# A change to a kernel

A Trainium2 kernel in raw Bass. Each change is traced through the code before it is run; then its result is given, and at the end why.

## The inputs

From the reference program:

~~~python
D_MODEL = 2048
BATCH = 1
SEQ = 256
DEPTH = 2
N_A_LAYERS = DEPTH // 2
N_B_LAYERS = DEPTH - N_A_LAYERS
SSM_WIDTH = D_MODEL // 2
SSM_GROUP = 16
SSM_GROUPS = SSM_WIDTH // SSM_GROUP
SSM_STATE = 64
DT_MIN = 0.001
DT_MAX = 0.1
N_HEADS = 16
HEAD_DIM = 128
N_KV_HEADS = 4
HEADS_PER_KV = N_HEADS // N_KV_HEADS
ATTN_WIDTH = N_HEADS * HEAD_DIM
KV_WIDTH = N_KV_HEADS * HEAD_DIM
N_BRANCH = 3
CMP_BLOCK = 32
CMP_STRIDE = 16
SEL_BLOCK = 64
N_SELECT = 16
WINDOW = 512
Q_BLOCK = 64
B_IN_WIDTH = ATTN_WIDTH * (1 + N_BRANCH) + N_BRANCH * N_HEADS
LN_EPS = 1e-5
DEEPNORM_ALPHA = (2 * DEPTH) ** 0.25
DEEPNORM_BETA = (8 * DEPTH) ** -0.25
MASK_VALUE = -1e30
FORCE_SCORE = 1e6
N_RET_HEADS = D_MODEL // (2 * HEAD_DIM)
N_NA_HEADS = D_MODEL // (2 * HEAD_DIM)
N_DIFF_HEADS = D_MODEL // (2 * HEAD_DIM)
N_X_HEADS = 4
X_HEAD_DIM = 128
N_MEM = 256
GRID_W = 64
NA_WIN_ROWS = 8
NA_WIN_COLS = 16
RET_CHUNK = 128
ATTN_BLOCK = 128
FFN_HIDDEN = -((-8 * D_MODEL) // (3 * 256)) * 256
def setup_inputs(seed=0):
    out = dict(first_inputs(seed))
    for name, value in second_inputs(seed + 1).items():
        if name != "x":
            out[name + "_2"] = value
    return out
def setup_inputs(seed=0):
    import zlib
    import numpy as np
    out = dict(_drawn_inputs(seed))
    spreads = {}
    factors = {'a_lam_re': 64.0,
     'a_lam_im': 48.056,
     'a_log_dt': 50.376,
     'a_b_re': 64.0,
     'a_b_im': 64.0,
     'a_c_re': 64.0,
     'a_c_im': 64.0,
     'a_b_glu': 8.0,
     'cmp_pos_k': 8.0,
     'cmp_pos_v': 8.0,
     'norm_xattn_g_2': 8.0,
     'norm_mem_g_2': 8.0,
     'norm_ffn_g_2': 2.766,
     'ret_out_g_2': 5.851,
     'na_q_g_2': 8.0,
     'na_k_g_2': 8.0,
     'na_rpb_2': 3.428,
     'diff_q_g_2': 7.781,
     'diff_k_g_2': 5.177,
     'lambda_k2_2': 3.317,
     'diff_out_g_2': 5.717,
     'xq_g_2': 8.0,
     'xk_g_2': 8.0}
    for name, (base, spread) in spreads.items():
        noise = np.random.default_rng([zlib.crc32(name.encode()), seed]).standard_normal(out[name].shape)
        drawn = base * np.exp(spread * noise) if base else spread * noise
        out[name] = jnp.asarray(drawn.astype(out[name].dtype))
    for name, factor in factors.items():
        out[name] = (out[name] * factor).astype(out[name].dtype)
    return out
~~~

## The kernel

This version passes the check below. Parts that the changes do not touch are left out, as marked.

~~~python
import math
from itertools import chain as join
from contextlib import ExitStack, contextmanager
import numpy as np
import concourse.bass as bass
from concourse import mybir
F32 = mybir.dt.float32
F32R = mybir.dt.float32r
ALU = mybir.AluOpType
ACT = mybir.ActivationFunctionType
AX_X = mybir.AxisListType.X
P = 128
D = 2048
T = 256
MT = T // P
FT = D // P
SLOTS = 4
SPLIT_SLOTS = 2
SLOT = 2048
HALF = SLOT // 2
COLS = 512
SSM_TILES = 8
STATES = 64
GROUP = 16
NH = 16
DH = 128
KVH = 4
BLOCK, STRIDE = 32, 16
NCMP = (T - BLOCK) // STRIDE + 1
BRANCHES = 3
NGATE = BRANCHES * NH
H8 = 8
GRID = 64
ROWS = T // GRID
WIN_R, WIN_C = 8, 16
RPB_R, RPB_C = 2 * WIN_R - 1, 2 * WIN_C - 1
XH = 4
# ... lines 38 to 40 left out
DEPTH = 2
ALPHA = (2 * DEPTH) ** 0.25
LN_EPS, RMS_EPS = 1e-5, 1e-6
SCALE = DH ** -0.5
NEG = -1e30
# ... lines 46 to 65 left out
def alternate(steps, blocks=None, counts=()):
    for k, _ in enumerate(steps):
        for _ in range(counts[k] if k < len(counts) else 0):
            next(blocks)
# ... lines 70 to 74 left out
        self.eng, self.sem, self.n = eng, sem, 0
# ... lines 76 to 81 left out
    def __init__(self, plan, src, kt, cols, blocks, chunks, style, iters=1, hidden=False):
        self.src, self.kt, self.cols, self.blocks, self.style = src, kt, cols, blocks, style
        self.iters, self.body, self.hidden = iters, chunks // iters, hidden
        self.block0, self.chunk0 = plan["blocks"], plan["chunks"]
# ... lines 86 to 100 left out
        self.block0, self.blocks = plan["blocks"], blocks
        plan["blocks"] += blocks
def program(nc, a, out):
    ctx = ExitStack()
    with ctx:
        def sb(name, *shape, dt=F32):
            return ctx.enter_context(nc.sbuf_tensor(name, list(shape), dt))
        def ps(name, *shape):
            return ctx.enter_context(nc.psum_tensor(name, list(shape), F32))
        def sem(name):
            return ctx.enter_context(nc.semaphore(name))
        ring = sb("ring", P, SLOTS, SLOT)
        xtok = sb("xtok", P, MT, D)
        wH = sb("wH", P, SPLIT_SLOTS, SLOT, dt=F32R)
        wL = sb("wL", P, SPLIT_SLOTS, SLOT, dt=F32R)
        actH = sb("actH", P, FT, T, dt=F32R)
        actL = sb("actL", P, FT, T, dt=F32R)
        with ExitStack() as over:
# ... lines 119 to 124 stand in the diff
        score = sb("score", P, 2, 512)
        probT = sb("probT", P, 2, 512)
        ident = sb("ident", P, P)
        flip = sb("flip", P, P)
        mean_of = sb("mean_of", P, P)
        causal = sb("causal", P, MT, T)
# ... lines 131 to 144 left out
        consts = sb("consts", P, 5)
# ... lines 146 to 151 left out
        kcmpT = sb("kcmpT", P, KVH, NCMP)
# ... lines 153 to 158 stand in the diff
        root = sb("root", P, MT)
        rstd = sb("rstd", P, MT)
        head_rms = sb("head_rms", P, 2, 4)
        neg_max = sb("neg_max", P, 2, MT)
# ... lines 163 to 166 left out
        psA = ps("psA", P, 2, 512)
        psB = ps("psB", P, 512)
        psC = ps("psC", P, 512)
# ... lines 170 to 178 left out
        hs = area(10752, MT, D)
        rowsA, rowsB, rowsC = area(8192, P), area(8320, P), area(8448, P)[0:64, :]
        uT, zT5, glT = (area(2048 * k, 8, T) for k in range(3))
        gT = uT
# ... lines 183 to 198 left out
        gate_w = area(8704, FT, NGATE)
        oT = area(10752, NH, T)
        rqT, rkT, rgT = (area(2048 * k, H8, T) for k in range(3))
        rv = area(6144, MT, H8 * DH)
        nqT, nkT, nv = area(12288, H8, T), rkT, rv
        table = area(8192, H8, 2 * T)
        dqT, dkT = area(0, NH, T), area(4096, NH, T)
        dv = area(8192, MT, D)
        xqT = area(0, XH, T)
        xoT = area(1024, XH, T)
        silu_g, hid_f = ffn_tmp[:, 0, :, :], ffn_tmp[:, 1, :, :]
        A_RE, A_IM, A_DT, A_D, A_BGLU = 0, 32, 64, 96, 104
# ... lines 211 to 213 left out
        landed = [sem(f"weights_landed_{s}") for s in range(SLOTS)]
        blocks_done = sem("weight_blocks_done")
        drained = [sem(f"chunks_drained_{p}") for p in range(2)]
        x_landed = [sem(f"x_landed_{k}") for k in range(2)]
        mem_landed, consts_landed = sem("mem_landed"), sem("consts_landed")
        ldt_landed, b_landed, ln_landed = sem("ldt_landed"), sem("b_landed"), sem("ln_landed")
        pad_landed, pad_stored, bias_landed = sem("pad_landed"), sem("pad_stored"), sem("bias_landed")
        masks_made, causal_made, lags_made = sem("masks_made"), sem("causal_made"), sem("lags_made")
        ident_made = sem("ident_made")
        pool_step, dve_step, act_step = sem("pool_step"), sem("dve_step"), sem("act_step")
        cols_turned, cols_copied = sem("cols_turned"), sem("cols_copied")
# ... lines 225 to 231 left out
        h_made, l_made = sem("weight_highs_made"), sem("weight_lows_made")
        act_h, act_l = sem("activation_highs_made"), sem("activation_lows_made")
# ... lines 234 to 239 left out
        probs_ready, probs_turned, probT_ready, o_ready, o_used = (
            sem("probs_ready"), sem("probs_turned"), sem("probT_ready"), sem("o_ready"), sem("o_used"))
        branch_summed = sem("branch_summed")
        s5_dt, s5_exp, s5_frac0, s5_trig0 = sem("s5_dt"), sem("s5_theta"), sem("s5_frac0"), sem("s5_trig0")
        bbar_ready, c_signed = sem("s5_bbar_ready"), sem("s5_c_signed")
# ... lines 245 to 249 left out
        pos_ready, cmp_sum, cmp_bias_ready, cmp_hid_ready, cmp_out, cmp_ready = (
# ... lines 251 to 256 stand in the diff
            sem("lam_ready"))
# ... lines 258 to 263 left out
        plan = {"blocks": 0, "chunks": 0}
# ... lines 265 to 267 left out
        def feat(w, first, tiles, iters=1):
# ... lines 269 to 273 left out
        def tok(w, first, chunks, blocks, iters=1, k0=0, hidden=False):
# ... lines 275 to 280 left out
        kv_mem = [(feat(a["w_xkv_2"][l], 0, XH), tok(a["w_xkv_2"][l], 1, 1, 4)) for l in range(DEPTH)]
        glu_at = columns(a["a_w_glu"][0], 8, 2 * P)
        s5_glu = Dense(plan, lambda i, c, b: glu_at(c), 8, 2 * P, 1, 4, "feat")
        s5_out = tok(a["a_w_out"][0], 0, 4, 2, 2)
        kv_cmp = [feat(a["kv_w"], 4 * k, KVH) for k in range(2)]
        cmp_w1 = [Loose(plan, 2) for _ in range(2)]
# ... lines 287 to 320 left out
        def attn(q, k, K, v, mode, bias=None, gate=None, first=True, last=True, halves=1, **more):
# ... lines 322 to 324 left out
        for hh in range(2):
            nsa.append([])
            for r in range(BRANCHES):
                part = []
                for h8 in range(NH // 2):
# ... lines 330 to 332 left out
                    if r == 0:
                        u = attn(qT[:, h8, :], kcmpT[:, g, :], NCMP, lambda t, o, g=g: vcmp[:, g, :], "bias",
                                 cmp_mask[:, :, :], gate)
                    else:
# ... lines 337 to 343 stand in the diff
                    part.append(u)
# ... lines 345 to 359 left out
        for part in (*nsa[0], *nsa[1], na, xat[0], dif, xat[1]):
# ... lines 361 to 375 left out
        for part in (norm_mem, norm_ret, norm_na, norm_x[0], norm_c, norm_do, norm_x[1]):
# ... lines 377 to 379 left out
        TURN_X, TURN_MEM, TURN_LN1, TURN_MIX, TURN_XA, TURN_FFN = 0, (1, 2), 3, (4, 7), (5, 8), (6, 9)
        RMS_MEM, LN1, LN2, RMS_MIX, RMS_XA, RMS_FFN = 0, 1, 2, (3, 6), (4, 7), (5, 8)
# ... lines 382 to 387 left out
            return mem_banks[n % 2] if n // 8 in TURN_MEM else turn_banks[n % IN_FLIGHT]
# ... lines 389 to 397 stand in the diff
        def await_chunk(eng, ph, c):
            eng.wait_ge(drained[ph.pair(c)], (ph.chunk0 + c) // 2 + 1)
        def await_turn(eng, call):
            eng.wait_ge(turned_l, FT * (call + 1))
        def drain_chunk(eng, ph, i, c, fn):
            eng.wait_ge(blocks_done, ph.blocks_before(i, c, ph.blocks))
            first = 2 * ph.pair(c)
# ... lines 405 to 415 stand in the diff
# ... lines 416 to 442 left out
        def _(sp):
            sp.dma_start(ldt2[64:96, :], a["a_log_dt"][0].rearrange("(j h) -> j h", h=2)).then_inc(ldt_landed, 16)
# ... lines 445 to 450 stand in the diff
                sp.dma_start(dst, src).then_inc(landed[slot], 16)
# ... lines 452 to 501 left out
        def _(pool):
# ... lines 503 to 562 left out
            pool.engine_nop().then_inc(masks_made, 1)
            pool.wait_ge(pad_landed, 16)
            pool.dma_start(rpb_dram, rpb_pad[:, :]).then_inc(pad_stored, 16)
# ... lines 566 to 572 stand in the diff
                for h in range(2):
                    rows_b = wide_bc[:, 0:2, :].rearrange("p s (j h c) -> p s j h c", h=2, c=GROUP)[:, :, :, h, :]
                    pool.tensor_scalar(
                        rows_b, bbar[:, :, 4 * GROUP * i:4 * GROUP * (i + 1)].rearrange("p s (j c) -> p s j c", c=GROUP),
                        state_half[:, h:h + 1], None, ALU.mult).then_inc(z_written, 1)
                    pool.tensor_scalar(
                        wide_bc[:, 2:4, STATES * h:STATES * (h + 1)], c_raw[:, :, STATES * i:STATES * (i + 1)],
                        group_half[:, h:h + 1], None, ALU.mult).then_inc(z_written, 1)
            def phase(q):
                i, j = s5_pair(q)
                sin, cos = s5_sin[q % 2], s5_cos[q % 2]
                if q >= 2:
                    pool.wait_ge(h_ready, 4 * (q - 1))
                for k in range(2):
                    chain.add(pool.tensor_scalar(cos[:, k, :], time_row, ssm[:, 3, 4 * i + j + k:4 * i + j + k + 1],
                                                 None, ALU.mult))
                chain.settle()
                chain.add(pool.tensor_scalar(sin, cos, ROUND, None, ALU.add))
                chain.settle()
# ... lines 592 to 600 stand in the diff
# ... lines 601 to 612 left out
# ... lines 613 to 620 stand in the diff
# ... lines 621 to 647 left out
        def _(pe):
# ... lines 649 to 651 left out
            def turn_steps(call, src, rms=None):
                for k in range(FT // 2):
# ... lines 654 to 662 left out
                    for f in range(2):
                        for m in range(MT):
                            ins = pe.transpose(bank[:, (f * MT + m) * P:(f * MT + m + 1) * P],
                                               src[:, m, (2 * k + f) * P:(2 * k + f + 1) * P], ident[:, :])
                    ins.then_inc(turned, 1)
# ... lines 668 to 674 stand in the diff
                pe.wait_ge(l_made, ph.blocks_before(i, c, b) * 2 + 2)
# ... lines 676 to 704 left out
            def block_steps(ph, turn_call=None):
                for i in range(ph.iters):
                    for c in range(ph.body):
                        for b in range(ph.blocks):
                            one_block(ph, i, c, b, turn_call if i == 0 else None)
                            yield
# ... lines 711 to 739 left out
            def attend(part):
                for t in range(len(part) + 3):
                    if t < len(part):
                        u = part[t]
                        n = u["n"]
                        if "scores_after" in u:
# ... lines 746 to 754 stand in the diff
                        u = part[t - 1]
                        n, K = u["n"], u["K"]
# ... lines 757 to 768 stand in the diff
                        n, K = u["n"], u["K"]
# ... lines 770 to 774 left out
                        kts = -(-K // P)
# ... lines 776 to 783 stand in the diff
# ... lines 784 to 800 left out
            def s5_turn(i):
                pe.wait_ge(z_written, 4 * (i + 1))
                if i >= 1:
                    pe.wait_ge(z_copied, i)
                for z in range(4):
                    ins = pe.transpose(psB[:, z * P:(z + 1) * P], wide_bc[:, z, :], ident[:, :])
                ins.then_inc(z_turned, 1)
            def s5_inputs(q):
                i, j = s5_pair(q)
                pe.wait_ge(z_copied, i + 1)
                if q >= 1:
                    pe.wait_ge(bu_read, 4 * q)
                for s in range(2):
                    for k in range(2):
                        rows_ = slice(32 * (j + k), 32 * (j + k + 1))
                        ins = pe.matmul(psA[:, k, s * T:(s + 1) * T], turned_bc[i % 2][rows_, s, :],
                                        uT[rows_, i, :], start=True, stop=True)
                ins.then_inc(bu_ready, 1)
            def s5_outputs(q):
# ... lines 820 to 823 left out
                for part in range(4):
                    for k in range(2):
                        rows_ = slice(32 * (j + k), 32 * (j + k + 1))
                        ins = pe.matmul(psC[rows_, (i % 2) * T:(i % 2 + 1) * T], turned_bc[i % 2][:, 2 + part // 2, rows_],
# ... lines 828 to 837 stand in the diff
                        s5_outputs(q - 1)
                    if q + 1 < HALVES:
                        s5_inputs(q + 1)
                    if q % 2 == 0 and q // 2 + 1 < SSM_TILES:
                        s5_turn(q // 2 + 1)
                    yield
            def mem_turn(l):
                if l == 1:
                    await_chunk(pe, kv_mem[0][1], 0)
# ... lines 847 to 857 stand in the diff
# ... lines 858 to 861 left out
            await_chunks(pe, kv_cmp[1])
            pe.wait_ge(pos_ready, 4)
# ... lines 864 to 886 stand in the diff
# ... lines 887 to 968 left out
        def _(act):
# ... lines 970 to 974 left out
            def rms_rows(call, src):
                root_of_mean_square(call, 0)
                act.wait_ge(rstd_ready, call + 1)
                for k in range(2):
                    cols = slice(k * D // 2, (k + 1) * D // 2)
                    act.activation(hs[:, 1, cols], src[:, 1, cols], ACT.Identity, scale=rstd[:, 1:2])\
                        .then_inc(scaled[1], 1)
            def turn_out(call, gain=None):
                for _ in turn_steps(call, gain):
                    pass
            def turn_steps(call, gain=None):
                for n in range(8 * call, 8 * call + 8):
                    act.wait_ge(turned, n + 1)
                    for f in range(2):
# ... lines 989 to 991 left out
                        act.activation(actH[:, k, :], bank, ACT.Identity, scale=scale).then_inc(turned_h, 1)
# ... lines 993 to 1003 stand in the diff
                if first >= SPLIT_SLOTS:
                    act.wait_ge(blocks_done, number - (SPLIT_SLOTS - 1))
                for k in range(2):
                    cols = slice(k * HALF, (k + 1) * HALF)
                    act.copy(wH[:, split_slot, cols], ring[:, slot, cols]).then_inc(h_made, 1)
            def split_at(n):
# ... lines 1010 to 1016 stand in the diff
                    drain_chunk(act, ph, i, c, fn)
# ... lines 1018 to 1022 left out
            def block_steps(ph, fn=None):
                for i in range(ph.iters):
                    for c in range(ph.body):
                        for b in range(ph.blocks):
                            one_block(ph, i, c, b, fn)
                            yield
# ... lines 1029 to 1050 left out
            def attend(part):
                for t in range(len(part) + 3):
                    if t < len(part):
# ... lines 1054 to 1061 stand in the diff
                    yield
                    if 0 <= t - 1 < len(part):
                        u = part[t - 1]
                        n, K = u["n"], u["K"]
                        act.wait_ge(probs_turned, n + 1)
# ... lines 1067 to 1073 stand in the diff
            turn_out(TURN_X)
            def small_numbers():
                act.wait_ge(cols_turned, 1)
                act.copy(colsA[:, :], psA[:, 0, 0:P]).then_inc(cols_copied, 1)
                act.copy(colsB[:, :], psA[:, 1, 0:P]).then_inc(cols_copied, 1)
# ... lines 1079 to 1092 left out
                act.wait_ge(s5_frac0, 1)
                act.activation(ssm[:, 4, :], ssm[:, 3, :], ACT.Sin, scale=TURN).then_inc(s5_trig0, 1)
                chain.add(act.activation(ssm[:, 5, :], ssm[:, 3, :], ACT.Abs))
# ... lines 1096 to 1105 stand in the diff
                act.activation(sin, cos, ACT.Sin, scale=TURN).then_inc(trig_ready, 1)
                chain.add(act.activation(cos, cos, ACT.Abs))
                chain.settle()
                act.activation(cos, cos, ACT.Sin, scale=-TURN, bias=consts[:, 2:3]).then_inc(trig_ready, 1)
            def s5_turned(i):
                act.wait_ge(z_turned, i + 1)
                act.copy(turned_bc[i % 2], psB[:, :].rearrange("p (a b) -> p a b", a=4)).then_inc(z_copied, 1)
            def s5_gelu(k):
                act.wait_ge(y_summed, SSM_TILES // 2 * (k + 1))
# ... lines 1115 to 1148 stand in the diff
                    ins = act.activation(glT[:, ft, :], src[:, f, :], ACT.Sigmoid,
                                         bias=colsA[:, A_BGLU + ft:A_BGLU + ft + 1])
                    if f == 0:
                        chain.add(ins)
# ... lines 1153 to 1166 stand in the diff
                               bias=cmp_bias[:, s:s + 1]).then_inc(cmp_hid_ready, 1)
            dense(kv[0])
            act.wait_ge(gate_sum, 1)
            act.activation(gates[:, :, :], psB[:, 0:MT * NGATE].rearrange("p (m n) -> p m n", m=MT),
                           ACT.Sigmoid).then_inc(gate_ready, 1)
# ... lines 1172 to 1263 left out
        def _(dve):
# ... lines 1265 to 1288 left out
            def rms_rows(call, src):
                mean_squares(call, src, False)
                for k in range(2):
                    cols = slice(k * D // 2, (k + 1) * D // 2)
                    dve.tensor_scalar(hs[:, 0, cols], src[:, 0, cols], rstd[:, 0:1], None, ALU.mult)\
                        .then_inc(scaled[0], 1)
# ... lines 1295 to 1316 left out
            def turn_out(call, gain=None):
                for _ in turn_steps(call, gain):
                    pass
            def turn_steps(call, gain=None):
                for n in range(8 * call, 8 * call + 8):
                    dve.wait_ge(turned_h, 2 * n + 2)
                    for f in range(2):
# ... lines 1324 to 1326 left out
                        dve.scalar_tensor_tensor(out=actL[:, k, :], in0=bank, scalar=scale,
                                                 in1=actH[:, k, :].bitcast(F32), op0=ALU.mult,
                                                 op1=ALU.subtract).then_inc(turned_l, 1)
# ... lines 1330 to 1341 stand in the diff
                    dve.wait_ge(h_made, number * 2 + (k + 1))
                    dve.tensor_tensor(wL[:, split_slot, cols], ring[:, slot, cols],
# ... lines 1344 to 1350 stand in the diff
                    if then is not None:
# ... lines 1352 to 1357 left out
            def block_steps(ph, fn=None):
                for i in range(ph.iters):
                    for c in range(ph.body):
                        for b in range(ph.blocks):
                            one_block(ph, i, c, b, fn)
                            yield
# ... lines 1364 to 1396 left out
            def attend(part):
                for t in range(len(part) + 3):
                    if 0 <= t - 1 < len(part):
# ... lines 1400 to 1407 left out
                        chain.settle()
# ... lines 1409 to 1416 stand in the diff
                        src = psA[:, n % 2, :].rearrange("p (m k) -> p m k", m=MT)[:, :, 0:K]
                        s = score[:, n % 2, :].rearrange("p (m k) -> p m k", m=MT)[:, :, 0:K]
# ... lines 1419 to 1425 stand in the diff
                            ins = dve.scalar_tensor_tensor(out=s, in0=later[:, :, :], scalar=-u["bias"] / SCALE,
                                                           in1=src, op0=ALU.mult, op1=ALU.add)
                        else:
# ... lines 1429 to 1435 stand in the diff
                            ins = dve.tensor_scalar(neg_max[:, n % 2, :], neg_max[:, n % 2, :], SCALE, None,
# ... lines 1437 to 1447 left out
                            ins = dve.tensor_copy(u["to"], psC[:, :].rearrange("p (o t) -> p o t", o=2))
                        else:
                            ins = dve.tensor_copy(u["to"], psC[:, 0:T])
# ... lines 1451 to 1473 left out
            def keep(ph, dst):
# ... lines 1475 to 1486 stand in the diff
# ... lines 1487 to 1491 left out
            def small_numbers():
# ... lines 1493 to 1533 left out
# ... lines 1534 to 1550 stand in the diff
                def wide(v):
                    return v.rearrange("p (j c) -> p j c", c=GROUP)
                dve.wait_ge(b_landed, 64)
                br, bi = wide(b_raw[:, 0, :]), wide(b_raw[:, 1, :])
                for k, (x, y, op) in enumerate(((br, bi, ALU.subtract), (bi, br, ALU.add))):
                    chain.add(dve.tensor_tensor(wide(bbar[:, k, :]), x, per_state(V(12)), ALU.mult))
                    chain.add(dve.tensor_tensor(wide(bbar_t), y, per_state(V(13)), ALU.mult))
                    chain.settle()
# ... lines 1559 to 1571 stand in the diff
                                         in1=psC[:, (i % 2) * T:(i % 2 + 1) * T], op0=ALU.mult, op1=ALU.add)\
                    .then_inc(y_summed, 1)
            def s5_steps():
                for q in range(HALVES):
# ... lines 1576 to 1606 left out
# ... lines 1607 to 1616 stand in the diff
                x = glT[:, 2 * c:2 * c + 2, :]
                await_chunk(dve, s5_glu, c)
# ... lines 1619 to 1631 left out
            for s, x in enumerate((kcT, vcT)):
                dve.memset(x[:, KVH, BLOCK:T], 0.0).then_inc(pos_ready, 1)
# ... lines 1634 to 1643 stand in the diff
                    .then_inc(cmp_bias_ready, 1)
            keep(kv[0], ksT)
            dve.wait_ge(gate_ready, 1)
            for m in range(MT):
                dve.tensor_scalar(gates[:, m, 0:NH], gates[:, m, 0:NH], row_ok[:, m:m + 1], None, ALU.mult)\
# ... lines 1649 to 1789 left out
~~~

## The check

Each version is built for the chip and then run in the instruction-level simulator with its race detector on. The run must end, and the outputs must be finite and agree with the reference within bounds. A version can fail by a data race, a semaphore race, a deadlock, NaN or inf, wrong values, a read of memory that it has not written, or a refusal by the build. The simulator fills memory that was never written with NaN and refuses most reads of bytes that still belong to an earlier tile. The race detector takes semaphore waits and drains, with what follows from them, as order. Queue order serves between TensorE's matmuls and transposes, except in the row-tile case below; on another engine it does not order a compute instruction's write after an earlier compute instruction's read, whatever the distance. It also counts as data races, when nothing orders them, two engines on one PSUM bank and 32-partition quadrant, reads included; two matmuls from different row tiles of one tiling mode into one bank and quadrant; and two Pool instructions in which different Q7 cores both read or both write the same 16 partitions, the cores being counted from each operand's start partition. A wait on an engine's compute instruction covers its earlier compute instructions. Most reads of SBUF or PSUM bytes last written under another tensor's name are refused, padding included.

## Change 1, to the kernel above

~~~diff
--- before.py
+++ after.py
@@ -119,6 +119,12 @@
             hidH = over.enter_context(nc.sbuf_tensor("hidH", [P, FFN_PARTS[0], T], F32R))
             hidL = over.enter_context(nc.sbuf_tensor("hidL", [P, FFN_PARTS[0], T], F32R))
             ffn_tmp = over.enter_context(nc.sbuf_tensor("ffn_tmp", [P, 2, 2, T], F32))
+            geluL = over.enter_context(nc.sbuf_tensor("geluL", [P, 8, T], F32R))
+        geluH = hidL[:, 8:16, :]
+        with ExitStack() as over:
+            over.enter_context(nc.sbuf_tensor("below_gates", [P, 10752], F32))
+            gateH = over.enter_context(nc.sbuf_tensor("gateH", [P, FT, NGATE], F32R))
+            gateL = over.enter_context(nc.sbuf_tensor("gateL", [P, FT, NGATE], F32R))
         arena = sb("arena", P, 14848)
         mem_kT = sb("mem_kT", P, DEPTH, XH, T)
         mem_v = sb("mem_v", P, DEPTH, MT, XH * DH)
@@ -153,6 +159,7 @@
         spare = sb("spare", P, KVH * DH)
         vcmp = spare[0:NCMP, :].rearrange("p (g d) -> p g d", g=KVH)
         rpb_pad = sb("rpb_pad", H8 * RPB_R, P)
+        mark = sb("mark", P, 1)
         stats = sb("stats", P, MT, 24)
         moments = sb("moments", P, MT, 2)
         mean_sq = sb("mean_sq", P, MT)
@@ -251,6 +258,7 @@
             sem("pos_ready"), sem("cmp_sum"), sem("cmp_bias_ready"), sem("cmp_hid_ready"), sem("cmp_out"),
             sem("cmp_ready"))
         gate_w_landed = sem("gate_w_landed")
+        gate_h, gate_l = sem("gate_w_high_made"), sem("gate_w_low_made")
         gate_sum, gate_ready = sem("gate_sum"), sem("gate_ready")
         lg_abs, lg_ln, lg_ready, lam_prod, lam_sum, lam_exp, lam_ready = (
             sem("lg_abs"), sem("lg_ln"), sem("lg_ready"), sem("lam_prod"), sem("lam_sum"), sem("lam_exp"),
@@ -337,7 +345,7 @@
                         kk, vv = ((ksT, v_slc), (kwT, v_win))[r - 1]
                         u = attn(qT[:, h8, :], kk[:, g, :], T,
                                  lambda t, o, g=g, vv=vv: vv[:, t, g * DH:(g + 1) * DH], "bias",
-                                 causal[:, :, :], gate)
+                                 causal[:, :, :], gate, causal=True)
                     u.update(fin="gate", r=r, h=h, h8=h8, output_after=(b_z[hh][r], h8 // 2))
                     if hh == 1 and r == 0 and h8 == 0:
                         u.update(scores_after=b_q[1])
@@ -389,9 +397,15 @@
         def turn_room(n):
             return len(mem_banks) if n // 8 in TURN_MEM else IN_FLIGHT
         HALVES = 2 * SSM_TILES
+        S5_FILL = [1] * 28 + [0, 0, 1, 0]
         def s5_pair(q):
             return q // 2, 2 * (q % 2)
         LN_POOL = 3 * D // 4
+        W1_BLOCKS = range(cmp_w1[0].block0, cmp_w1[1].block0 + cmp_w1[1].blocks)
+        def spans(u):
+            if "causal" in u:
+                return [(0, P, P), (1, T, T)]
+            return [(m, m * T, u["K"]) for m in range(MT)]
         def await_chunks(eng, ph):
             for last in (ph.end - 2, ph.end - 1):
                 eng.wait_ge(drained[last % 2], last // 2 + 1)
@@ -405,11 +419,15 @@
             src = acc[:, first, :].rearrange("p (f t) -> p f t", t=T) if ph.style == "feat" else \
                 acc[:, first:first + 2, :]
             fn(i, c, src).then_inc(drained[ph.pair(c)], 1)
-        SPLITS = [(gT, 8, 0), (glT, 8, 0), (oT, NH, 0), (rgT, H8, 0), (nqT, H8, H8), (xoT, XH, 0),
-                  (dqT, NH, 0), (xoT, XH, 0)]
+        def into(H, L, first, n):
+            return H[:, first:first + n, :], L[:, first:first + n, :]
+        SPLITS = [(src, n, *into(H, L, first, n)) for src, n, H, L, first in (
+            (gT, 8, geluH, geluL, 0), (glT, 8, actH, actL, 0), (oT, NH, actH, actL, 0), (rgT, H8, actH, actL, 0),
+            (nqT, H8, actH, actL, H8), (xoT, XH, actH, actL, 0), (dqT, NH, actH, actL, 0),
+            (xoT, XH, actH, actL, 0))]
         S_GELU, S_GLU, S_NSA, S_RET, S_NA, S_X, S_DIF = 0, 1, 2, 3, 4, (5, 7), 6
         def split_steps(upto):
-            return sum(n // 4 for _, n, _ in SPLITS[:upto])
+            return sum(n // 4 for _, n, _, _ in SPLITS[:upto])
         rows = [
             (rowsA[A_RE:A_RE + 32, :], a["a_lam_re"][0].rearrange("(j h) p -> j (h p)", h=2)),
             (rowsA[A_IM:A_IM + 32, :], a["a_lam_im"][0].rearrange("(j h) p -> j (h p)", h=2)),
@@ -445,6 +463,8 @@
             def fetch(src, ph, slot, number, first):
                 if first >= SLOTS:
                     sp.wait_ge(l_made, number * 2 - 2 * (SLOTS - 1))
+                if first - SLOTS in W1_BLOCKS:
+                    sp.wait_ge(blocks_done, first - SLOTS + 1)
                 dst = ring[:, slot, :]
                 if ph is not None:
                     dst = dst.rearrange("p (t n) -> p t n", t=ph)
@@ -566,7 +586,6 @@
             pool.wait_ge(b_landed, 64)
             pool.tensor_scalar(c_raw[:, 1, :], c_raw[:, 1, :], -1.0, None, ALU.mult).then_inc(c_signed, 1)
             pool.wait_ge(c_signed, 1)
-            pool.wait_ge(bbar_ready, 1)
             def widen(i):
                 if i >= 1:
                     pool.wait_ge(z_turned, i)
@@ -592,9 +611,13 @@
                 chain.add(pool.tensor_scalar(sin, sin, ROUND, None, ALU.subtract))
                 chain.settle()
                 pool.tensor_tensor(cos, cos, sin, ALU.subtract).then_inc(phase_ready, 1)
+            pool.wait_ge(s5_frac0, 1)
+            phase(0)
+            phase(1)
+            pool.wait_ge(bbar_ready, 1)
             widen(0)
-            phase(0)
-            for q in range(1, HALVES):
+            widen(1)
+            for q in range(2, HALVES):
                 phase(q)
                 if q % 2 == 1 and q < HALVES - 1:
                     widen((q + 1) // 2)
@@ -613,8 +636,8 @@
             pool.wait_ge(act_l, split_steps(S_GLU + 1))
             chain.add(pool.memset(causal[:, :, :], 0.0))
             chain.settle()
-            pool.affine_select(out=causal[:, :, :], in_=causal[:, :, :], compare_op=ALU.is_ge, fill=NEG, base=0,
-                               pattern=[[P, MT], [-1, T]], channel_multiplier=1).then_inc(causal_made, 1)
+            pool.affine_select(out=causal[:, :, :], in_=causal[:, :, :], compare_op=ALU.is_ge, fill=NEG, base=P,
+                               pattern=[[0, MT], [-1, T]], channel_multiplier=1).then_inc(causal_made, 1)
             load_ln(0)
             pool.dma_start(gate_w, a["b_w_in"][0, :, NH * DH * (1 + BRANCHES):].rearrange(
                 "(t p) n -> p t n", p=P)).then_inc(gate_w_landed, 16)
@@ -668,7 +691,7 @@
                     if k % 2 == 1:
                         yield
             def one_block(ph, i, c, b, turn_call=None, splits=()):
-                xH, xL = (hidH, hidL) if ph.hidden else (actH, actL)
+                xH, xL = (geluH, geluL) if ph is s5_glu else (hidH, hidL) if ph.hidden else (actH, actL)
                 if b == 0 and ph.chunk0 + c >= 2:
                     pe.wait_ge(drained[ph.pair(c)], ph.pair_uses(i, c))
                 pair = acc[:, 2 * ph.pair(c):2 * ph.pair(c) + 2, :]
@@ -746,9 +769,9 @@
                             await_chunks(pe, u["scores_after"])
                         if n >= 2:
                             pe.wait_ge(biased, n - 1)
-                        for m in range(MT):
-                            ins = pe.matmul(psA[:, n % 2, m * T:m * T + u["K"]], u["q"][:, m * P:(m + 1) * P],
-                                            u["k"], start=True, stop=True)
+                        for m, at, K in spans(u):
+                            ins = pe.matmul(psA[:, n % 2, at:at + K], u["q"][:, m * P:(m + 1) * P],
+                                            u["k"][:, 0:K], start=True, stop=True)
                         ins.then_inc(scores_ready, 1)
                     yield
                     if 0 <= t - 1 < len(part):
@@ -757,12 +780,12 @@
                         pe.wait_ge(probs_ready, n + 1)
                         if n >= 1:
                             pe.wait_ge(probT_ready, n)
-                        for m in range(MT):
+                        for m, at, K in spans(u):
                             for kt in range(-(-K // P)):
                                 w = min(P, K - kt * P)
-                                ins = pe.transpose(psB[0:w, kt * T + m * P:kt * T + (m + 1) * P],
-                                                   score[:, n % 2, m * T + kt * P:m * T + kt * P + w],
-                                                   ident[:, :])
+                                to = kt * T + (0 if "causal" in u and kt == 1 else m * P)
+                                ins = pe.transpose(psB[0:w, to:to + P],
+                                                   score[:, n % 2, at + kt * P:at + kt * P + w], ident[:, :])
                         ins.then_inc(probs_turned, 1)
                     if 0 <= t - 2 < len(part):
                         u = part[t - 2]
@@ -776,8 +799,9 @@
                         for o in range(u["halves"]):
                             for kt in range(kts):
                                 w = min(P, K - kt * P)
-                                ins = pe.matmul(psC[:, o * T:(o + 1) * T], u["v"](kt, o),
-                                                probT[0:w, n % 2, kt * T:(kt + 1) * T],
+                                first = P if "causal" in u and kt == 1 else 0
+                                ins = pe.matmul(psC[:, o * T + first:(o + 1) * T], u["v"](kt, o),
+                                                probT[0:w, n % 2, kt * T:(kt + 1) * T - first],
                                                 start=u["first"] and kt == 0 and o == 0,
                                                 stop=u["last"] and kt == kts - 1,
                                                 skip_group_check=u["halves"] == 2)
@@ -828,10 +852,6 @@
                                         s5_work[q % 2][part][:, k, :], start=part == 0, stop=part == 3)
                 ins.then_inc(y_ready, 1)
             def s5_steps():
-                pe.wait_ge(cols_copied, 3)
-                s5_turn(0)
-                pe.wait_ge(lam_exp, 1)
-                s5_inputs(0)
                 for q in range(HALVES):
                     yield
                     if q >= 1:
@@ -847,11 +867,15 @@
                 yield from turn_steps(TURN_MEM[l], hs, RMS_MEM)
             items = join(block_steps(s5_z), *(join(mem_turn(l), block_steps(kv_mem[l][0], TURN_MEM[l]),
                                                    block_steps(kv_mem[l][1])) for l in range(DEPTH)))
-            for _ in s5_steps():
-                next(items, None)
-            for _ in items:
-                pass
+            next(items)
+            pe.wait_ge(cols_copied, 3)
+            s5_turn(0)
+            next(items)
+            pe.wait_ge(lam_exp, 1)
+            s5_inputs(0)
+            alternate(s5_steps(), items, S5_FILL)
             s5_outputs(HALVES - 1)
+            next(items)
             pe.wait_ge(act_l, split_steps(S_GELU + 1))
             dense(s5_glu)
             dense(s5_out, splits=[S_GLU])
@@ -864,23 +888,20 @@
             for s, (ph, src) in enumerate(zip(cmp_w1, (kcT, vcT))):
                 for b in range(ph.blocks):
                     n = ph.block0 + b
-                    pe.wait_ge(l_made, 2 * n + 2)
+                    pe.wait_ge(landed[n % SLOTS], 16 * (n // SLOTS + 1))
                     for j in range(16):
                         at = 16 * b + j
-                        for part, w in enumerate((wH, wL)):
-                            w1 = w[:, n % SPLIT_SLOTS, j * P:(j + 1) * P].bitcast(F32)
-                            ins = pe.matmul(psA[:, s, 0:(KVH + 1) * NCMP], w1,
-                                            src[:, :, at:at + (NCMP - 1) * STRIDE + 1:STRIDE],
-                                            start=at == 0 and part == 0, stop=at == BLOCK - 1 and part == 1)
+                        ins = pe.matmul(psA[:, s, 0:(KVH + 1) * NCMP], ring[:, n % SLOTS, j * P:(j + 1) * P],
+                                        src[:, :, at:at + (NCMP - 1) * STRIDE + 1:STRIDE],
+                                        start=at == 0, stop=at == BLOCK - 1)
                     ins.then_inc(blocks_done, 1)
             dense(kv[0])
-            pe.wait_ge(gate_w_landed, 16)
+            pe.wait_ge(gate_l, 1)
             for m in range(MT):
                 for k in range(FT):
-                    for part, x in enumerate((actH, actL)):
-                        ins = pe.matmul(psB[:, m * NGATE:(m + 1) * NGATE],
-                                        x[:, k, m * P:(m + 1) * P].bitcast(F32), gate_w[:, k, :],
-                                        start=k == 0 and part == 0, stop=k == FT - 1 and part == 1)
+                    for part, (x, w) in enumerate(((actH, gateH), (actH, gateL), (actL, gateH))):
+                        ins = pe.matmul(psB[:, m * NGATE:(m + 1) * NGATE], x[:, k, m * P:(m + 1) * P], w[:, k, :],
+                                        start=k == 0 and part == 0, stop=k == FT - 1 and part == 2)
             ins.then_inc(gate_sum, 1)
             pe.wait_ge(cmp_hid_ready, 2)
             pe.matmul(psC[:, 0:KVH * NCMP], w2[:, 0, :], cmp_hid[:, 0, :], start=True, stop=True)\
@@ -993,11 +1014,11 @@
                     if n % 2 == 1:
                         yield
             def split(which, ready=None):
-                src, n, first = SPLITS[which]
+                src, n, high, _ = SPLITS[which]
                 for k in range(0, n, 4):
                     if ready is not None:
                         act.wait_ge(ready, k // 4 + 1)
-                    act.activation(actH[:, first + k:first + k + 4, :], src[:, k:k + 4, :], ACT.Identity)\
+                    act.activation(high[:, k:k + 4, :], src[:, k:k + 4, :], ACT.Identity)\
                         .then_inc(act_h, 1)
             def split_weights(slot, split_slot, number, landings, first):
                 act.wait_ge(landed[slot], landings)
@@ -1010,7 +1031,7 @@
                 split_weights(n % SLOTS, n % SPLIT_SLOTS, n, 16 * (n // SLOTS + 1), n)
             def one_block(ph, i, c, b, fn):
                 n = ph.block(c, b) + 1
-                if n < plan["blocks"]:
+                if n < plan["blocks"] and n not in W1_BLOCKS:
                     split_weights(n % SLOTS, n % SPLIT_SLOTS, ph.blocks_before(i, c, b) + 1,
                                   i * (16 * ph.body * ph.blocks // SLOTS) + 16 * (n // SLOTS + 1), n)
                 if b == ph.blocks - 1 and fn is not None:
@@ -1054,8 +1075,8 @@
                         u = part[t]
                         n = u["n"]
                         act.wait_ge(max_ready, n + 1)
-                        for m in range(MT):
-                            s = score[:, n % 2, m * T:m * T + u["K"]]
+                        for m, at, K in spans(u):
+                            s = score[:, n % 2, at:at + K]
                             act.activation(s, s, ACT.Exp, bias=neg_max[:, n % 2, m:m + 1],
                                            scale=SCALE if u["mode"] == "alibi" else 1.0,
                                            accum_out=denom[:, n % 2, m:m + 1]).then_inc(exp_ready, 1)
@@ -1067,7 +1088,7 @@
                         if n >= 2:
                             act.wait_ge(o_ready, n - 1)
                         w = min(K, P)
-                        size = T * -(-K // P)
+                        size = T + P if "causal" in u else T * -(-K // P)
                         act.copy(probT[0:w, n % 2, 0:size], psB[0:w, 0:size]).then_inc(probT_ready, 1)
             act.wait_ge(ident_made, 1)
             split_at(0)
@@ -1096,10 +1117,13 @@
                 chain.settle()
                 act.activation(ssm[:, 5, :], ssm[:, 5, :], ACT.Sin, scale=-TURN, bias=consts[:, 2:3])\
                     .then_inc(s5_trig0, 1)
+                yield
+                yield
+                yield
+                rms_rows(RMS_MEM, hs)
             numbers = small_numbers()
             for _ in block_steps(s5_u):
                 next(numbers, None)
-            rms_rows(RMS_MEM, hs)
             def s5_trig(q):
                 sin, cos = s5_sin[q % 2], s5_cos[q % 2]
                 act.wait_ge(phase_ready, q + 1)
@@ -1115,34 +1139,36 @@
                 g = gT[:, 4 * k:4 * k + 4, :]
                 act.activation(g, g, ACT.Gelu_apprx_tanh).then_inc(gelu_done, 1)
             def s5_steps():
-                s5_turned(0)
-                s5_trig(0)
                 for q in range(HALVES):
-                    if q + 1 < HALVES:
-                        s5_trig(q + 1)
-                    else:
+                    if q + 1 == HALVES:
                         s5_gelu(0)
                     yield
                     if q % 2 == 0 and q // 2 + 1 < SSM_TILES:
                         s5_turned(q // 2 + 1)
                     yield
+                    if q + 1 < HALVES:
+                        s5_trig(q + 1)
+            def mem_v_out(dst):
+                return lambda i, c, src: act.activation(dst[:, :, :], src, ACT.Identity)
             def mem_keep(ph, dst):
                 if ph.style == "feat":
                     return block_steps(ph, lambda i, c, src: act.activation(
                         dst[:, 2 * c:2 * c + 2, :], src, ACT.Identity))
-                return block_steps(ph, lambda i, c, src: act.activation(dst[:, :, :], src, ACT.Identity))
+                return block_steps(ph, mem_v_out(dst) if ph is not kv_mem[-1][1] else None)
             items = join(
                 block_steps(s5_z, lambda i, c, src: act.activation(
                     zT5[:, bass.ds(i * 4 + 2 * c, 2), :], src, ACT.Silu)),
                 *(join(turn_steps(TURN_MEM[l], G_MEM + 16 * l), mem_keep(kv_mem[l][0], mem_kT[:, l]),
                        mem_keep(kv_mem[l][1], mem_v[:, l])) for l in range(DEPTH)))
-            for _ in s5_steps():
-                next(items, None)
-            for _ in items:
-                pass
-            await_chunks(act, kv_mem[1][1])
+            s5_trig(0)
+            next(items)
+            s5_turned(0)
+            next(items)
+            alternate(s5_steps(), items, S5_FILL)
+            next(items)
             s5_gelu(1)
             split(S_GELU, gelu_done)
+            drain_chunk(act, kv_mem[1][1], 0, 0, mem_v_out(mem_v[:, 1]))
             def glu_gate(i, c, src):
                 for f in range(2):
                     ft = 2 * c + f
@@ -1153,14 +1179,14 @@
                         chain.settle()
                 return ins
             dense(s5_glu, glu_gate)
+            await_chunks(act, kv_mem[1][1])
             split(S_GLU, glu_mixed)
             dense(s5_out)
             root_of_mean_square(LN1, 1)
             turn_out(TURN_LN1)
             alternate(head_roots(norm_mem), join(*(block_steps(ph) for ph in kv_cmp)), [2, 2, 2, 2])
-            for ph in cmp_w1:
-                for b in range(ph.blocks):
-                    split_at(ph.block0 + b + 1)
+            act.copy(mark[:, :], consts[:, 0:1]).then_inc(h_made, 2 * len(W1_BLOCKS))
+            split_at(W1_BLOCKS.stop)
             for s in range(2):
                 act.wait_ge(cmp_bias_ready, s + 1)
                 act.activation(cmp_hid[:, s, :], psA[:, s, 0:KVH * NCMP], ACT.Gelu_apprx_tanh,
@@ -1330,12 +1356,11 @@
                     if n % 2 == 1:
                         yield
             def split(which):
-                src, n, first = SPLITS[which]
+                src, n, high, low = SPLITS[which]
                 for k in range(0, n, 4):
                     dve.wait_ge(act_h, split_steps(which) + k // 4 + 1)
-                    dve.tensor_tensor(actL[:, first + k:first + k + 4, :], src[:, k:k + 4, :],
-                                      actH[:, first + k:first + k + 4, :].bitcast(F32), ALU.subtract)\
-                        .then_inc(act_l, 1)
+                    dve.tensor_tensor(low[:, k:k + 4, :], src[:, k:k + 4, :], high[:, k:k + 4, :].bitcast(F32),
+                                      ALU.subtract).then_inc(act_l, 1)
             def split_weights(slot, split_slot, number):
                 for k in range(2):
                     cols = slice(k * HALF, (k + 1) * HALF)
@@ -1344,7 +1369,7 @@
                                       wH[:, split_slot, cols].bitcast(F32), ALU.subtract).then_inc(l_made, 1)
             def one_block(ph, i, c, b, fn, then=None):
                 n = ph.block(c, b) + 1
-                if n < plan["blocks"]:
+                if n < plan["blocks"] and n not in W1_BLOCKS:
                     split_weights(n % SLOTS, n % SPLIT_SLOTS, ph.blocks_before(i, c, b) + 1)
                 if b == ph.blocks - 1 and fn is not None:
                     drain_chunk(dve, ph, i, c, fn)
@@ -1409,8 +1434,13 @@
                         if u["gate"] is not None:
                             chain.add(dve.tensor_tensor(f, f, u["gate"], ALU.mult))
                             chain.settle()
-                        dve.tensor_tensor(s, s, f.unsqueeze(2).to_broadcast([P, MT, K]), ALU.mult)\
-                            .then_inc(probs_ready, 1)
+                        if "causal" in u:
+                            for m, at, K in spans(u):
+                                s = score[:, n % 2, at:at + K]
+                                ins = dve.tensor_scalar(s, s, f[:, m:m + 1], None, ALU.mult)
+                        else:
+                            ins = dve.tensor_tensor(s, s, f.unsqueeze(2).to_broadcast([P, MT, K]), ALU.mult)
+                        ins.then_inc(probs_ready, 1)
                     if t < len(part):
                         u = part[t]
                         n, K = u["n"], u["K"]
@@ -1419,7 +1449,11 @@
                         dve.wait_ge(scores_ready, n + 1)
                         if n >= 2:
                             dve.wait_ge(probs_turned, n - 1)
-                        if u["mode"] == "bias":
+                        if "causal" in u:
+                            ins = dve.scalar_tensor_tensor(
+                                out=score[:, n % 2, P:2 * T], in0=psA[:, n % 2, P:2 * T], scalar=SCALE,
+                                in1=u["bias"].rearrange("p m k -> p (m k)")[:, P:2 * T], op0=ALU.mult, op1=ALU.add)
+                        elif u["mode"] == "bias":
                             ins = dve.scalar_tensor_tensor(out=s, in0=src, scalar=SCALE, in1=u["bias"],
                                                            op0=ALU.mult, op1=ALU.add)
                         elif u["mode"] == "alibi":
@@ -1429,7 +1463,12 @@
                             ins = dve.tensor_scalar(s, src, SCALE, None, ALU.mult)
                         ins.then_inc(biased, 1)
                         dve.wait_ge(biased, n + 1)
-                        ins = dve.tensor_reduce(neg_max[:, n % 2, :], s, AX_X, ALU.max, negate=True)
+                        if "causal" in u:
+                            for m, at, K in spans(u):
+                                ins = dve.tensor_reduce(neg_max[:, n % 2, m:m + 1], score[:, n % 2, at:at + K], AX_X,
+                                                        ALU.max, negate=True)
+                        else:
+                            ins = dve.tensor_reduce(neg_max[:, n % 2, :], s, AX_X, ALU.max, negate=True)
                         if u["mode"] == "alibi":
                             chain.add(ins)
                             chain.settle()
@@ -1475,12 +1514,12 @@
                 dense(ph, copy_to(ph, dst))
             def keep_steps(ph, dst):
                 return block_steps(ph, copy_to(ph, dst))
+            split_weights(0, 0, 0)
+            turn_out(TURN_X)
             dve.wait_ge(ldt_landed, 16)
             dve.wait_ge(consts_landed, 16 * N_CONST)
             dve.tensor_copy(rowsA[64:96, :].rearrange("j (h p) -> j h p", h=2),
                             ldt2[64:96, :].unsqueeze(2).to_broadcast([32, 2, STATES])).then_inc(s5_dt, 1)
-            split_weights(0, 0, 0)
-            turn_out(TURN_X)
             def small(out_, x, y, op):
                 chain.add(dve.tensor_tensor(ssm[:, out_, :], x, y, op))
                 chain.settle()
@@ -1534,17 +1573,19 @@
                 small(9, V(9), V(10), ALU.add)
                 chain.add(dve.reciprocal(V(9), V(9)))
                 chain.settle()
-                yield
                 small(10, V(7), re, ALU.mult)
                 small(11, V(8), im, ALU.mult)
                 small(10, V(10), V(11), ALU.add)
                 small(12, V(10), V(9), ALU.mult)
-                yield
                 small(10, V(8), re, ALU.mult)
                 small(11, V(7), im, ALU.mult)
                 small(10, V(10), V(11), ALU.subtract)
                 small(13, V(10), V(9), ALU.mult)
-            numbers = small_numbers()
+                yield
+                s5_bbar()
+                yield
+                dve.wait_ge(mem_landed, 16)
+                rms_rows(RMS_MEM, hs)
             def s5_bbar():
                 def per_state(v):
                     return v.unsqueeze(2).to_broadcast([P, 32, GROUP])
@@ -1559,13 +1600,11 @@
                     chain.add(dve.tensor_tensor(bbar[:, k, :], bbar[:, k, :], bbar_t, op))
                     chain.settle()
                 dve.engine_nop().then_inc(bbar_ready, 1)
+            numbers = small_numbers()
             for _ in keep_steps(s5_u, uT):
                 next(numbers, None)
             for _ in numbers:
                 pass
-            s5_bbar()
-            dve.wait_ge(mem_landed, 16)
-            rms_rows(RMS_MEM, hs)
             def s5_sum(i):
                 dve.wait_ge(y_ready, 2 * i + 2)
                 dve.scalar_tensor_tensor(out=gT[:, i, :], in0=uT[:, i, :], scalar=colsA[:, A_D + i:A_D + i + 1],
@@ -1607,10 +1646,10 @@
                     yield
             items = join(block_steps(s5_z), *(join(turn_steps(TURN_MEM[l], G_MEM + 16 * l),
                                                    *(block_steps(ph) for ph in kv_mem[l])) for l in range(DEPTH)))
-            for _ in s5_steps():
-                next(items, None)
-            for _ in items:
-                pass
+            next(items)
+            next(items)
+            alternate(s5_steps(), items, S5_FILL)
+            next(items)
             s5_sum(SSM_TILES - 1)
             split(S_GELU)
             for c, _ in enumerate(block_steps(s5_glu)):
@@ -1634,10 +1673,9 @@
                 dve.tensor_copy(x[:, KVH, 0:BLOCK], colsC[:, BLOCK * s:BLOCK * (s + 1)]).then_inc(pos_ready, 1)
             alternate(head_norm(norm_mem), join(*(keep_steps(ph, dst) for ph, dst in zip(kv_cmp, (kcT, vcT)))),
                       [2, 2, 2, 2])
-            for ph in cmp_w1:
-                for b in range(ph.blocks):
-                    n = ph.block0 + b + 1
-                    split_weights(n % SLOTS, n % SPLIT_SLOTS, n)
+            dve.wait_ge(h_made, 2 * W1_BLOCKS.stop)
+            dve.engine_nop().then_inc(l_made, 2 * len(W1_BLOCKS))
+            split_weights(W1_BLOCKS.stop % SLOTS, W1_BLOCKS.stop % SPLIT_SLOTS, W1_BLOCKS.stop)
             for s, ph in enumerate(cmp_w1):
                 dve.wait_ge(blocks_done, ph.block0 + ph.blocks)
                 dve.tensor_copy(cmp_bias[:, s:s + 1], psA[:, s, KVH * NCMP:KVH * NCMP + 1])\
~~~

### Trace

1. Hunks in order.
- Allocation: `geluL`, `geluH = hidL[:, 8:16, :]`, `gateH` and `gateL` are overlays under `arena`.
- `mark` [P,1]; semaphores `gate_h`, `gate_l`.
- `causal=True` on the slc/win units; `S5_FILL`, `W1_BLOCKS`, `spans`; `SPLITS` gains destination pairs.
- SP: `fetch` gains a `blocks_done` wait. Pool: `phase(0)`, `phase(1)` and `widen(1)` move, and the causal mask base becomes P.
- PE: operands of `s5_glu`, spans in scores/transposes/outputs, the S5 schedule, w1 read from `ring`, gate matmul on `gateH`/`gateL`.
- ACT: split targets, skipping of W1 blocks, spans, moved `rms_rows`, late drain of the last mem_v, `mark` copy adding to `h_made`.
- DVE: the matching splits, skips, span arithmetic, moved `s5_bbar`, nop adding to `l_made`.

2. Splits of the gelu. ACT writes `high[:, k:k+4, :]` into `geluH`, that is `hidL` tiles 8 to 11 and then 12 to 15, with `act_h` +1 each. DVE writes `geluL` after `act_h >= k//4 + 1` and adds to `act_l`. PE waits `act_l >= split_steps(S_GELU + 1)` = 2 and reads `(geluH, geluL)` for `s5_glu` only. The writer's names, `hidL` and `geluL`, match the reader's. `split_steps` now unpacks four fields, and `SPLITS` rows hold four (`src, n, *into(...)`). Could `gate_w` (words 8704 to 9471) land on `geluH` while PE reads it? Pool's DMA follows `act_l >= split_steps(S_GLU + 1)`; that split waits `glu_mixed`, which follows the last `s5_glu` drain, and the drain waits `blocks_done`. Ordered. The exact base of `hidL` rests on `FFN_PARTS`, which is left out.

3. Causal spans. For m=0 the span is (128, K=128), for m=1 (256, K=256), so `psA` columns 128 to 511 are written and DVE reads `P:2*T`, the same range. Mask: `base=P`, pattern `[0, MT], [-1, T]` keeps 128 + p - t >= 0. Row m=0 uses columns 128 to 255, so key t-128 <= p; row m=1 uses all 256, so t <= 128+p. Both are right. Transposes: m=0 kt=0 goes to column 0, m=1 kt=0 to 128, m=1 kt=1 to 256. ACT copies `T + P` = 384. The output matmul for kt=1 reads probT 256 to 383 into `psC` columns 128 to 255, accumulating on columns that kt=0 wrote. Does the add hit set bits? By the Trainium skill's PSUM page a matmul without `first_mm` adds where an earlier matmul set the bit, and kt=0 covered all 256 columns. Closed.

4. W1 blocks without a split. `Loose(plan, 2)` twice gives 4 blocks. ACT adds 8 to `h_made` once; DVE waits `h_made >= 2 * W1_BLOCKS.stop` and adds 8 to `l_made`. Both totals agree with two per block. PE now waits `landed[n % SLOTS]` at 16 per landing and reads `ring` directly. Could SP overwrite a W1 slot early, since `l_made` jumps before PE reads? `if first - SLOTS in W1_BLOCKS: sp.wait_ge(blocks_done, first - SLOTS + 1)` holds the refill until that block's matmuls are done. ACT's `split_at(W1_BLOCKS.stop)` waits `blocks_done` for the wH slot through `number - (SPLIT_SLOTS - 1)`. Both sides hold.

5. Pool order. `phase(0)` and `phase(1)` now follow `s5_frac0 >= 1`, the same semaphore that ACT takes before reading `ssm[:, 3, :]`. For q=0,1 there is no `h_ready` wait. `widen(0)` then follows `bbar_ready`, and `widen(1)` waits `z_turned >= 1`, which PE gives in `s5_turn(0)`; this needs `z_written >= 4` from `widen(0)` and `cols_copied >= 3`. The loop from q=2 calls `widen(2)` at q=3 and `widen(7)` at q=13, so no tile is repeated or skipped. Closed.

6. S5 fill. `S5_FILL` has 32 entries summing to 29, and each `s5_steps` yields 2 × 16 = 32 times. With two `next(items)` before and one after, 32 items are drawn on each engine. Whether the item generators hold exactly 32 rests on `feat` and `tok`, which are left out. The late mem_v drain: ACT's `one_block` gets fn None for `kv_mem[-1][1]`, then `drain_chunk(act, kv_mem[1][1], 0, 0, ...)` supplies the `drained` increment before `dense(s5_glu, ...)`. PE's `s5_glu` chunks on that pair wait on it, and ACT's route to it (`s5_gelu(1)`, `split`) does not depend on `s5_glu`. No cycle.

7. Gate projection. Before, PE ran `pe.wait_ge(gate_w_landed, 16)` and read `gate_w` itself. Now it runs `pe.wait_ge(gate_l, 1)` and reads `gateH[:, k, :]` and `gateL[:, k, :]`. Who writes those tensors? The names occur in the allocation hunk and in this PE matmul only. Who increments `gate_l`? It occurs in `gate_h, gate_l = sem("gate_w_high_made"), sem("gate_w_low_made")` and in this wait only.

8. Could a left-out line be the producer? The left-out lines are unchanged text of the earlier version, in which none of `gate_h`, `gate_l`, `gateH`, `gateL` existed, so a use there would have been an undefined name. Hunk offsets leave no gap either: the ACT hunk at 1153 is 14 lines for 14 at offset 26, and the next hunk at 1330 starts at 1356, still 26. The final DVE hunk, at 1634 → 1673, ends at the `cmp_bias` copy with no gate split. On ACT, after the `cmp_hid` activations comes `dense(kv[0])`, then `act.wait_ge(gate_sum, 1)`. On DVE, after `cmp_bias` comes `keep(kv[0], ksT)`, then `dve.wait_ge(gate_ready, 1)`. Pool's DMA still increments `gate_w_landed`, and no printed line now waits on it.

9. Following it through: `gate_l` stays 0. PE finishes `dense(kv[0])` and stops at `gate_l >= 1`. `gate_sum` is never incremented, so ACT stops at `gate_sum >= 1`; `gate_ready` is then never given, so DVE stops. SP fills the free ring slots and stops on `l_made`. The high/low split of the gate weights is absent while its consumer is present.

10. Weighing. The places before this point (the W1 slots, the gelu overlay, the causal spans) close on printed lines, apart from overlay bases and item counts that are left out. The missing producer is certain on every schedule, and the wait stands ahead of any read of the unwritten `gateH`, so the hang comes before a refused read. The forecast is a run that stops with PE waiting on `gate_l`.

Verdict before the run: it deadlocks (chance of passing: 3 in 100).

### Result

The version deadlocked.

~~~text
DeadlockException: Deadlock detected!
simulate(): machine quiescent with 65 timeline(s) still parked — deadlock:
  core 0 I-19832: parked on SemWait { wait: SyncWait { sync_type: semaphore, id: 186, ant_name: Some("gate_sum"), wait_mode: sem_ge_imm, wait_value: Some(1), wait_reg: None }, receive_overhead_ns: 8 }
  core 0 I-23473: parked on SemWait { wait: SyncWait { sync_type: semaphore, id: 187, ant_name: Some("gate_ready"), wait_mode: sem_ge_imm, wait_value: Some(1), wait_reg: None }, receive_overhead_ns: 7 }
  core 0 I-2978: parked on SemWait { wait: SyncWait { sync_type: semaphore, id: 157, ant_name: Some("o_used"), wait_mode: sem_ge_imm, wait_value: Some(9), wait_reg: None }, receive_overhead_ns: 35 }
[cut]
~~~

## Trying a fix

Steps 7 to 9 found it: nothing fills `gateH` or `gateL` or raises `gate_l`. The message shows the wake: waits for `gate_sum` at 1 and `gate_ready` at 1, with `o_used` at 9 likely downstream. It is cut before any `gate_l` wait. Both halves need writers.

~~~diff
--- before.py
+++ after.py
@@ -1193,4 +1193,6 @@
                                bias=cmp_bias[:, s:s + 1]).then_inc(cmp_hid_ready, 1)
             dense(kv[0])
+            act.wait_ge(gate_w_landed, 16)
+            act.copy(gateH[:, :, :], gate_w).then_inc(gate_h, 1)
             act.wait_ge(gate_sum, 1)
             act.activation(gates[:, :, :], psB[:, 0:MT * NGATE].rearrange("p (m n) -> p m n", m=MT),
@@ -1682,4 +1684,6 @@
                     .then_inc(cmp_bias_ready, 1)
             keep(kv[0], ksT)
+            dve.wait_ge(gate_h, 1)
+            dve.tensor_tensor(gateL[:, :, :], gate_w, gateH[:, :, :].bitcast(F32), ALU.subtract).then_inc(gate_l, 1)
             dve.wait_ge(gate_ready, 1)
             for m in range(MT):
~~~

ACT writes `gateH` after the landing, DVE the remainder after `gate_h`, and PE is released by `gate_l`. Both writers stand after the `kv[0]` work and before the waits on PE's result, so no cycle appears. The halves fill arena words 10752 to 12287, clear of `gate_w` at 8704 to 9471; `oT` takes them after `gate_ready`. The risks are a left-out tenant of those words and a race or wrong value that the deadlock hid. Chance of passing: 85 in 100.

The patched version passed the check.

The run confirms that the deadlock is gone and that the printed check passes; the patched version was not run on a chip. The patch cures the fault, since it supplies the data as well as the counts. That `oT` follows `gate_ready`, and that no other tenant holds arena words 10752 to 12287 while the halves are in use, rest partly on left-out lines.

## Why change 1 failed

The rule is that a wait for a count needs an increment that can reach it. It comes from the code. Before the change `pe.wait_ge(gate_w_landed, 16)` met it, because Pool's DMA gave that count and also filled `gate_w`, which PE read. A chip would hang too: the Trainium skill's page on hangs lists an unsatisfiable semaphore wait as a usual cause (not run).

The trace in hindsight. The forecast of a deadlock was right. Steps 7 and 8 decided it, by looking for the producer on every queue and then testing whether a left-out line could be one; both hold, and so does step 9.

Recounting step 6: `S5_FILL` is 28 + 1 = 29 over 32 entries, and 2 + 29 + 1 = 32 items. How many items the generators hold, and the overlay base in step 2, rested on left-out lines. The patched version passes with these parts unchanged, which settles both doubts as far as the check goes.

To carry over. When a consumer is switched to a new semaphore and new split buffers, find the instruction that increments that semaphore and the ones that write those buffers before accepting the consumer's wait.
